# A change to a kernel

A Trainium2 kernel in raw Bass. Each change is traced through the code before it is run; then its result is given, and at the end why.

## The inputs

From the reference program:

~~~python
D_MODEL = 1024
BATCH = 1
SEQ = 512
DEPTH = 2
D_MIX = D_MODEL
HG_HEADS = 4
HG_DK = 128
HG_DV = 128
HG_W = HG_HEADS * HG_DV
HG_CHUNK = 64
NSA_HEADS = 8
NSA_KV_HEADS = 2
NSA_DH = 64
NSA_G = NSA_HEADS // NSA_KV_HEADS
NSA_W = NSA_HEADS * NSA_DH
KV_W = NSA_KV_HEADS * NSA_DH
CMP_BLOCK = 32
CMP_STRIDE = 16
CMP_HIDDEN = 128
SLC_BLOCK = 64
SLC_TOPK = 16
SLC_Q_BLOCK = 64
WINDOW = 512
Q_BLOCK = 128
FORCE_SCORE = 1e4
ROPE_THETA = 500000.0
ROPE_DIM = NSA_DH // 4
PLE_DIM = 256
RMS_EPS = 1e-6
IN_SPLITS = (HG_W,) * 5 + (NSA_W,) + (KV_W,) * 6 + (3 * NSA_HEADS, NSA_W)
IN_COLS = 5 * HG_W + NSA_W + 6 * KV_W + 3 * NSA_HEADS + NSA_W
N_MIXERS = 3
MEM_LEN = 256
DA_HEADS = 8
DA_HEAD_DIM = 64
DA_QBLOCK = 128
ROPE_THETA_2 = 10000.0
POOL_WINDOWS = (2, 4, 8, 16)
POOL_GROUPS = len(POOL_WINDOWS)
POOL_GROUP_DIM = D_MODEL // POOL_GROUPS
RET_HEADS = 4
RET_QK_DIM = D_MODEL // RET_HEADS
RET_V_DIM = 2 * RET_QK_DIM
RET_CHUNK = 128
XA_HEADS = 4
D_FF = 2816
LN_EPS = 1e-5
def setup_inputs(seed=0):
    out = dict(first_inputs(seed))
    for name, value in second_inputs(seed + 1).items():
        if name != "x":
            out[name + "_2"] = value
    return out
def setup_inputs(seed=0):
    import zlib
    import numpy as np
    out = dict(_drawn_inputs(seed))
    spreads = {}
    factors = {'norm_g': 2.875,
     'hgrn_onorm_g': 6.525,
     'nsa_qnorm_g': 8.0,
     'nsa_knorm_g': 8.0,
     'cmp_pe': 6.379,
     'ple_norm_g': 7.566,
     'da_lam_k_2': 2.735,
     'da_subln_g_2': 23.909,
     'pool_b_2': 4.067,
     'pool_scale_2': 25.389}
    for name, (base, spread) in spreads.items():
        noise = np.random.default_rng([zlib.crc32(name.encode()), seed]).standard_normal(out[name].shape)
        drawn = base * np.exp(spread * noise) if base else spread * noise
        out[name] = __import__('jax').numpy.asarray(drawn.astype(out[name].dtype))
    for name, factor in factors.items():
        out[name] = (out[name] * factor).astype(out[name].dtype)
    return out
~~~

## The kernel

This version passes the check below. Parts that the changes do not touch are left out, as marked.

~~~python
from contextlib import ExitStack
import numpy as np
import concourse.bass as bass
from concourse import mybir
P = 128
T = 512
TT = T // P
D = 1024
KC = D // P
DEPTH = 2
NF = 22
MEM = 256
MT = MEM // P
NH = 8
# ... lines 15 to 35 left out
NEG = -1e30
# ... lines 37 to 47 left out
COL2, NPRM2 = columns([("ln_g", DEPTH * 4 * KC), ("ln_b", DEPTH * 4 * KC), ("subln", 1), ("pool_b", KC),
                       ("pool_s", KC), ("lam_q", 2), ("lam_k", 2), ("inv", 1), ("cnt", 64)])
NPRM = max(NPRM1, NPRM2)
CC, NCONST = columns([("mean", P), ("ident", P), ("block", P), ("e64", 32), ("e128", 32), ("rot", P)])
COUNTS = {
    "sumsq": dict(sq=KC, s2=KC - 2),
    "rms": dict(stat=1, act_stat=1, var=1, v=KC, xh=KC, xl=KC),
    "ln": dict(stat=2, act_stat=2, var=1, v=KC, xh=KC, xl=KC, hn=KC),
    "split": dict(xh=KC, xl=KC),
    "front": dict(slab=36, prod=36, took=2, ev_a=ACT_TOOK[-1], ev_v=DVE_TOOK[-1], kk=8, blocks=32, cmp_p=5, cmp_a=5,
                  cmp_v=3, lvl_k=4 * (LEVELS - 2), lvl_v=4 * LEVELS, lvl_p=4 * LEVELS, lbs=2, ax=12, hpv=4, ob=4,
                  gst=10, gsq=10, gvar=2, gact=2, grs=2, gbc=10, gused=10, rot=6, roped=6, xcos=6,
                  sil=1, ca_p=1, ca_v=2, ca_a=4, ca_t=1),
    "nsa": dict(qk=24, ex=64, mx=24, pn=24, tr=48, pt=48, pv=8, oe=4, yg=4, yh=4),
    "w_out": dict(slab=8, prod=4, took=4, r=KC // 2, sq=KC // 2, s2=KC - 2, s1=1, e2=1),
# ... lines 63 to 69 stand in the diff
    "xa_project": dict(slab=24, prod=16, took=10),
    "xa": dict(qk=16, ex=16, mx=16, pn=16, tr=16, pt=16, pv=4, oe=8),
    "xa_rest": dict(slab=8, prod=4, took=4),
    "pool": dict(slab=16, prod=12, took=6, pl=KC, plp=4, plz=KC, ple=KC, r=KC, sq=KC, s2=KC - 2),
    "split_memory": dict(msplit=2),
}
def plan():
# ... lines 77 to 81 left out
    for l in range(DEPTH):
        order += [("ffn_in", l, 0), ("ffn_out", l, 0), ("ln", l, 0)]
        if l == 0:
            order += [("da_prep", l, 0), ("da_project", l, 0), ("da", l, 0),
                      ("da_norm", l, 0), ("w_out", l, 1)]
# ... lines 87 to 91 left out
    now, stages = dict.fromkeys(sorted(keys), 0), []
    for kind, layer, which in order:
        add = dict(COUNTS[kind])
        if kind == "ln" and (layer, which) == (1, 3):
            add["xh"] = add["xl"] = add["hn"] = 0
        if kind == "ln" and (layer, which) == (1, 0):
            add["xh"] = add["xl"] = 0
        if kind == "da_norm":
            add["xh"] = add["xl"] = KC
        if kind == "pg" and layer == 1:
            add["sq"] = add["s2"] = 0
        if kind == "w_out" and which == 0:
            add["s1"] = 0
        before = stages[-1]["kind"] if stages else None
        stages.append(dict(kind=kind, layer=layer, which=which, before=before, pooled=before == "pool",
                           own_sq=before in ("sumsq", "pg", "pool"), **now))
        for k, n in add.items():
            now[k] = now.get(k, 0) + n
    return stages, now
class Steps:
# ... lines 112 to 117 left out
    def loop(self, trips, per):
# ... lines 119 to 121 left out
                self.reg = i * per
            yield i
        assert self.n - start == per, self.n - start
        self.reg = None
# ... lines 126 to 132 stand in the diff
    stages, total = plan()
    n_slabs = total["slab"]
    assert n_slabs == slabs.shape[0] and n_slabs % 4 == 0, (n_slabs, slabs.shape)
    ctx = ExitStack()
    with ctx:
# ... lines 138 to 155 left out
        tb = keep("tb", [P, 2, T])
# ... lines 157 to 174 left out
        xh, xl = keep("xh", [P, KC, T], f32r), keep("xl", [P, KC, T], f32r)
# ... lines 176 to 185 left out
        (dq, dk, dv, drop, dspr, dpa) = views([
            ("dq", [P, KC, T], f32), ("dk", [P, KC, T], f32), ("dv", [P, TT, D], f32),
            ("drop", [P, 2, T], f32), ("dspr", [16, 8 * P], f32), ("dpa", [P, 2, 2, 1280], f32)])
# ... lines 189 to 223 left out
        def turning(j, o):
            return (tb if j % 2 == 0 else sq)[:, o, :]
        bank = [ctx.enter_context(nc.psum_tensor(f"bank{i}", [P, T], f32)) for i in range(8)]
# ... lines 227 to 229 left out
        rot_m = cst[:, CC["rot"]:CC["rot"] + P]
# ... lines 231 to 261 left out
        prod = sem("prod")
        took_a, took_v = sem("took_a"), sem("took_v")
        loaded, params_in, side_in, block2_in, mem_in = (sem(n) for n in ("loaded", "params_in", "side_in",
# ... lines 265 to 268 left out
        S = {k: sem("s_" + k) for k in total if k not in ("slab", "prod", "took")}
# ... lines 270 to 272 left out
        def _(sp):
            for c in range(KC):
                sp.dma_start(h[:, c, :], x_t[c * P:(c + 1) * P, :]).then_inc(x_in[c], 16)
            for n in range(RING):
                sp.dma_start(raw[:, n, :], slabs[n]).then_inc(raw_in[n], 16)
# ... lines 278 to 291 left out
        def _(pool):
# ... lines 293 to 302 left out
            def norm(st):
                for c in range(KC):
                    pool.wait_ge(S["xh"], st["xh"] + c + 1)
                    if st["kind"] == "ln":
                        pool.wait_ge(S["hn"], st["hn"] + c + 1)
                    nc.gpsimd.tensor_tensor(xl[:, c, :], h[:, c, :] if st["kind"] == "ln" else tb[:, c % 2, :],
                                            xh[:, c, :], A.subtract).then_inc(S["xl"], 1)
# ... lines 310 to 314 left out
            def cosines(st, n, ready, x, table):
                for j in range(n):
                    if ready:
                        pool.wait_ge(S[ready], st[ready] + j + 1)
                    if j >= 2:
                        pool.wait_ge(S["roped"], st["roped"] + j - 1)
                    nc.gpsimd.tensor_tensor(sq[:, j % 2, :], x(j), table[:, 0, :], A.mult).then_inc(S["xcos"], 1)
            def front(st):
# ... lines 323 to 329 left out
                def cosine(j):
                    pool.wait_ge(S["gused"], st["gused"] + j + 1)
                    if j >= 2:
                        pool.wait_ge(S["roped"], st["roped"] + j - 1)
                    nc.gpsimd.tensor_tensor(sq[:, j % 2, :], proj[:, NORMED[j], :], rop[:, 0, :], A.mult
                                            ).then_inc(S["xcos"], 1)
# ... lines 336 to 384 left out
        def _(pe):
# ... lines 386 to 399 left out
            def part(dst, terms, first, last):
# ... lines 401 to 403 left out
                for i, (fixed, moving) in enumerate(terms):
                    for n, c in enumerate(cols):
                        out = nc.tensor.matmul(dst[:, c], fixed, moving[:, c], start=first and i + n == 0,
                                               stop=last and i == len(terms) - 1 and n == len(cols) - 1)
                return out
            def pair(slab, kind, act_h, act_l, w, high_in=None, low_in=None):
                banks = [bank[2 * kind + o][:, 0:w] for o in range(2)]
                for k in range(KC if low_in is None else KC + 1):
                    if low_in is None:
                        if high_in is not None:
                            high_in(k)
                        for o in range(2):
                            a, b = tile_of(slab + o, k)
                            last = passes(banks[o], a, b, act_h[:, k, :], act_l[:, k, :], k == 0, k == KC - 1)
                        continue
                    if k < KC:
                        high_in(k)
                        for o in range(2):
                            a, b = tile_of(slab + o, k)
                            part(banks[o], ((a, act_h[:, k, :]), (b, act_h[:, k, :])), k == 0, False)
                    if k:
                        low_in(k - 1)
                        for o in range(2):
                            a, _ = tile_of(slab + o, k - 1)
                            last = part(banks[o], ((a, act_l[:, k - 1, :]),), False, k == KC)
                return last
            def products(st, slab, ticket, step, pairs, split_base, act_h=xh, act_l=xl, w=T, resumed=False):
                if not resumed:
                    pe.wait_ge(took_a, ticket)
                    pe.wait_ge(took_v, ticket)
                def high_in(k):
                    pe.wait_ge(S["xh"], split_base + k + 1)
                def low_in(k):
                    pe.wait_ge(S["xl"], split_base + k + 1)
                def two(i):
                    for j in range(2):
                        pe.wait_ge(w_low, i * 4 + (slab + 2 * j + 2))
                        if ticket + j > 0:
                            pe.wait_ge(took_a, i * 2 + (ticket + j - 1))
                            pe.wait_ge(took_v, i * 2 + (ticket + j - 1))
                        two_steps = (high_in, low_in) if split_base is not None and j == 0 else ()
                        pair(slab + 2 * j, j, act_h, act_l, w, *two_steps).then_inc(prod, 1)
                if pairs == 2:
                    two(0)
# ... lines 448 to 458 stand in the diff
                    if split_base is not None:
                        steps = [(2 * s, False), (2 * s + 1, False), (2 * s, True), (2 * s + 1, True)]
                    for c, low in steps:
                        if split_base is not None:
                            pe.wait_ge(S["xl" if low else "xh"], split_base + c + 1)
                        k = c % 2
                        b_h, b_l = wh[:, n, k * 512:k * 512 + w], wl[:, n, k * 512:k * 512 + w]
                        for t in range(tiles):
                            ts = slice(t * P, (t + 1) * P)
                            terms = ((act_l[:, c, ts], b_h),) if low else ((act_h[:, c, ts], b_h), (act_h[:, c, ts], b_l))
                            last = part(bank[banks + t][:, 0:w], terms, c == 0 and not low, c == KC - 1 and low)
                    last.then_inc(prod, 1)
# ... lines 471 to 496 left out
            def front(st):
                token_major(st["slab"], st["took"], 4, xh, xl, TT, T, st["xl"] - KC)
                token_major(st["slab"] + 4, st["took"], 0, xh, xl, TT, VG, None)
# ... lines 500 to 571 left out
                def turn(j):
                    pe.wait_ge(S["gused"], st["gused"] + j + 1)
                    if j >= 2:
                        pe.wait_ge(S["roped"], st["roped"] + j - 1)
                    nc.tensor.matmul(bank[j % 2][:], rot_m, proj[:, NORMED[j], :], start=True, stop=True
                                     ).then_inc(S["rot"], 1)
# ... lines 578 to 621 left out
                for t in range(TT):
                    for hd in range(NH):
# ... lines 624 to 630 left out
                for j in range(4):
                    square_sums(6, 4, j, "e128")
# ... lines 633 to 644 left out
            def group_stats(st, n, name, spread_m):
                for j in range(n):
                    pe.wait_ge(S["gsq"], st["gsq"] + j + 1)
                    nc.tensor.matmul(bank[0][0:16, :], group_m(name, j), sq[:, j % 2, :], start=(j == 0),
                                     stop=(j == n - 1)).then_inc(S["gst"], 1)
                pe.wait_ge(S["grs"], st["grs"] + 1)
                for j in range(n):
                    if j >= 2:
# ... lines 653 to 663 stand in the diff
                    pe.wait_ge(S["pn"], st["pn"] + g + 1)
                    if g >= 2:
                        pe.wait_ge(S["pt"], st["pt"] + g - 1)
                    for k in range(dst_tiles(t)):
                        last = nc.tensor.transpose(bank[4 + t % 2][:, k * P:(k + 1) * P], src(t, k), ident)
                    last.then_inc(S["tr"], 1)
            def nsa(st):
                pe.wait_ge(S["roped"], st["roped"])
# ... lines 672 to 685 left out
                def turn(u, i):
# ... lines 687 to 690 left out
                    for n, head in enumerate(two_heads):
# ... lines 692 to 696 left out
                def values_unit(u):
                    pair_, br = u // 2, u % 2
                    o = bank[6 + pair_ % 2]
                    if br == 0:
                        if pair_ >= 2:
                            pe.wait_ge(S["oe"], st["oe"] + pair_ - 1)
# ... lines 703 to 736 left out
            def pg(st):
# ... lines 738 to 747 left out
                for j in range(4):
# ... lines 749 to 752 left out
                    two_steps = (lambda k: pe.wait_ge(S["xh"], st["xh"] - KC + k + 1),
                                 lambda k: pe.wait_ge(S["xl"], st["xl"] - KC + k + 1)) if j == 0 else ()
                    last = pair(st["slab"] + 2 * j, j % 2, xh, xl, T, *two_steps)
# ... lines 756 to 761 left out
            def ffn_in(st):
                products(st, st["slab"], st["took"], st["prod"], NF, st["xl"] - KC)
# ... lines 764 to 786 left out
                        a, b = tile_of(st["slab"] + k, o)
                        last = passes(bank[o][:], a, b, hh[:, k, :], hl[:, k, :], False, k == NF - 1)
                    if o % 2:
                        last.then_inc(prod, 1)
# ... lines 791 to 818 stand in the diff
                pe.wait_ge(took_v, st["took"])
                pe.wait_ge(S["dp_v"], st["dp_v"])
                nc.tensor.matmul(bank[6][:, 0:2], mean_m, lam[:, 0:2], start=True, stop=True).then_inc(S["dp_p"], 1)
                pe.wait_ge(S["roped"], st["roped"])
                def score_step(u, i):
# ... lines 824 to 826 left out
                    for t in STEPS[i]:
                        for c in range(2):
                            r = slice(64 * c, 64 * c + 64)
                            nc.tensor.matmul(score_home(u, t, c), dq[r, u, t * P:(t + 1) * P], dk[r, u, 0:(t + 1) * P],
# ... lines 831 to 847 left out
                for u in range(NH):
                    more = u + 1 < NH
# ... lines 850 to 862 left out
            def values(hd, st):
                pe.wait_ge(S["pt"], st["pt"] + 4 * hd + 4)
                if hd >= 2:
                    pe.wait_ge(S["oe"], st["oe"] + hd - 1)
# ... lines 867 to 876 left out
            def xa(st):
                tiles_left = 0 if st["layer"] else 2
                pe.wait_ge(took_a, st["took"] - tiles_left)
                pe.wait_ge(took_v, st["took"] - tiles_left)
# ... lines 881 to 888 left out
                def values_of(hd):
                    pe.wait_ge(S["pt"], st["pt"] + 4 * hd + 4)
                    if hd:
                        pe.wait_ge(S["oe"], st["oe"] + 2 * hd)
# ... lines 893 to 909 left out
            def pool_mix(st):
# ... lines 911 to 953 left out
                token_major(st["slab"] + 8, st["took"] + 4, 4, mh, ml, MT, T, None)
                statistics(2)
                statistics(3)
                token_major(st["slab"] + 12, st["took"] + 5, 4, mh, ml, MT, T, None)
                for c in range(4, KC):
                    statistics(c)
            def xa_rest(st):
                products(st, st["slab"], st["took"], st["prod"], 4, st["xl"] - KC)
            pe.wait_ge(consts_made, 3)
# ... lines 963 to 969 stand in the diff
        @blk.scalar
        def _(act):
            step = Steps(act, act_steps)
# ... lines 973 to 1011 left out
            def norm(st):
                last_one = st["kind"] == "ln" and (st["layer"], st["which"]) == (1, 3)
                b_mean, b_var, b_y = stat_banks(st)
                act.wait_ge(S["stat"], st["stat"] + 1)
# ... lines 1016 to 1022 stand in the diff
                    high(st["slab"] - 1 + RING)
                act.wait_ge(S["var"], st["var"] + 1)
                nc.scalar.activation(b_y, sq[:, 0, :], F.Abs_reciprocal_sqrt).then_inc(S["act_stat"], 1)
                for c in range(KC):
# ... lines 1027 to 1030 left out
                    if st["kind"] == "rms":
                        nc.scalar.copy(xh[:, c, :], v).then_inc(S["xh"], 1)
                    else:
# ... lines 1034 to 1038 left out
                        else:
                            nc.scalar.activation(xh[:, c, :], v, F.Identity, bias=b).then_inc(S["xh"], 1)
                            nc.scalar.activation(h[:, c, :], v, F.Identity, bias=b).then_inc(S["hn"], 1)
            def split_of(st, chunk):
                for c in range(KC):
                    nc.scalar.copy(xh[:, c, :], chunk(c)).then_inc(S["xh"], 1)
            def split(st):
                if st["which"] == 0:
                    act.wait_ge(S["oe"], st["oe"])
# ... lines 1048 to 1050 left out
                elif st["which"] == 1:
                    for c in range(KC):
                        act.wait_ge(S["r"], st["r"] - KC + c + 1)
                        nc.scalar.copy(xh[:, c, :], h[:, c, :]).then_inc(S["xh"], 1)
# ... lines 1055 to 1057 left out
                else:
                    act.wait_ge(S["oe"], st["oe"])
                    split_of(st, lambda c: xq[:, c, :])
            def copy_pairs(st, slab, ticket, step0, pairs, dst, w=T):
# ... lines 1062 to 1079 left out
            def front(st):
                act.wait_ge(S["xl"], st["xl"])
                act.wait_ge(S["v"], st["v"])
                act.dma_start(w1v[:], w1[st["layer"], 1]).then_inc(side_in, 16)
                copy_tiles(st["slab"], st["prod"], 4, TT, vt[:], T)
                copy_tiles(st["slab"] + 4, st["prod"] + 4, 0, TT, vgt[:], VG)
# ... lines 1086 to 1088 left out
                nc.scalar.activation(lbt[:, 1, :], lbt[:, 2, :], F.Sigmoid, scale=-1.0).then_inc(S["lbs"], 1)
                def chunk(j):
# ... lines 1091 to 1093 left out
                    if j < 4:
                        nc.scalar.activation(hk[:, j, :], b, F.Sigmoid, scale=-1.0).then_inc(S["ev_a"], 1)
# ... lines 1096 to 1182 left out
                act.dma_start(side[:], pp_w[st["layer"]]).then_inc(side_in, 16)
                act.dma_start(pin[:, 0:2, :], p_t[st["layer"]]).then_inc(side_in, 16)
# ... lines 1185 to 1195 left out
                nc.scalar.activation(sg[:], sg[:], F.Exp, scale=0.125).then_inc(S["ca_a"], 1)
                act.wait_ge(S["roped"], st["roped"] + 6)
# ... lines 1198 to 1223 left out
            def exp(st, unit, t, scale, buf, w):
                act.wait_ge(S["mx"], st["mx"] + 4 * unit + t + 1)
                nc.scalar.activation(buf, bank[t][:, 0:w], F.Exp, bias=small[:, 1, unit % 2, t:t + 1],
                                     scale=scale, accum_out=small[:, 2, unit % 2, t:t + 1]).then_inc(S["ex"], 1)
# ... lines 1228 to 1234 left out
            def nsa(st):
# ... lines 1236 to 1248 left out
                def turned(u, i):
# ... lines 1250 to 1255 left out
                    dst = ptt[:, u % 2, a:a + n, 0:t + 1, t * P:(t + 1) * P]
                    if n == 1:
                        src, dst = src[:, 0], dst[:, 0]
                    nc.scalar.copy(dst, src).then_inc(S["pt"], 1)
# ... lines 1260 to 1279 left out
            def pg(st):
# ... lines 1281 to 1298 left out
                if st["layer"] == 0:
                    high(st["slab"] + 7 + RING)
                    act.dma_start(side[:], w1[1, 0]).then_inc(w1k_in, 16)
                else:
                    act.dma_start(prm[:, 0:NPRM2], prm2).then_inc(side_in, 16)
# ... lines 1304 to 1330 left out
            def da_prep(st):
                table(F.Sin)
                act.wait_ge(S["dp_v"], st["dp_v"] + 2)
                nc.scalar.activation(drop[:, 1, :], tb[:, 0, :], F.Sin).then_inc(S["dp_a"], 1)
# ... lines 1335 to 1344 stand in the diff
            def da(st):
                table(F.Exp)
                act.wait_ge(S["dp_p"], st["dp_p"])
                nc.scalar.activation(lam[:, 0:2], bank[6][:, 0:2], F.Exp, scale=float(D)).then_inc(S["dp_a"], 1)
                def exps(u, i):
                    if u >= NH:
# ... lines 1351 to 1368 left out
                def out_head(hd):
                    act.wait_ge(S["pv"], st["pv"] + hd + 1)
                    nc.scalar.copy(dq[:, hd, :], bank[6 + hd % 2][:]).then_inc(S["oe"], 1)
                for i in range(3):
                    exps(0, i)
                for u in range(NH):
# ... lines 1375 to 1383 left out
                out_head(NH - 1)
            def da_norm(st):
                act.wait_ge(S["oe"], st["oe"])
                group_squares(st, [dq[:, j, :] for j in range(NH)])
                group_rstd(st)
                for c in range(KC):
                    act.wait_ge(S["gused"], st["gused"] + c + 1)
                    nc.scalar.copy(xh[:, c, :], dq[:, c, :]).then_inc(S["xh"], 1)
# ... lines 1392 to 1395 left out
                    copy_tiles(st["slab"] + 16 + 4 * half, st["prod"] + 8 + 4 * half, 4 + 2 * half, MT,
                               xv[:, :, 512 * half:512 * half + 512], T)
# ... lines 1398 to 1482 left out
        def _(dve):
# ... lines 1484 to 1493 left out
            def add_squares(st, c, sem_, value):
                dve.wait_ge(sem_, value)
                if c < KC - 2:
                    V.tensor_tensor(s2, s2, sq[:, c % 2, :], A.add).then_inc(S["s2"], 1)
# ... lines 1498 to 1502 left out
            def lower(st, c, src):
                dve.wait_ge(S["xh"], st["xh"] + c + 1)
                V.tensor_tensor(xl[:, c, :], src, xh[:, c, :], A.subtract).then_inc(S["xl"], 1)
                dve.wait_ge(S["xl"], st["xl"] + c + 1)
            def norm(st):
# ... lines 1508 to 1511 left out
                if ln:
# ... lines 1513 to 1520 left out
                    V.tensor_scalar(var, b_var, 0.0, eps, A.max, A.add).then_inc(S["var"], 1)
                    step(V.tensor_tensor(sg[:, 0, :], h[:, 0, :], b_mean, A.subtract))
                    dve.wait_ge(S["act_stat"], st["act_stat"] + 2)
                else:
                    dve.wait_ge(S["stat"], st["stat"] + 1)
                    V.tensor_scalar(var, b_var, RMS_EPS, None, A.add).then_inc(S["var"], 1)
# ... lines 1527 to 1531 left out
                for c in range(KC):
# ... lines 1533 to 1541 left out
                    else:
                        g = par(COL1, "norm_g" if st["which"] == 0 else "ple_g", st["layer"] * KC + c)
                        src = h[:, c, :]
                        if c >= 2:
                            dve.wait_ge(S["xl"], st["xl"] + c - 1)
# ... lines 1547 to 1551 left out
                elif not last_one:
                    dve.wait_ge(S["xl"], st["xl"] + KC)
# ... lines 1554 to 1569 left out
            def group_rstd(st, n, eps):
                dve.wait_ge(S["gst"], st["gst"] + n)
                V.tensor_scalar(s2[0:16, :], bank[0][0:16, :], eps, None, A.add).then_inc(S["gvar"], 1)
# ... lines 1573 to 1575 left out
            def front(st):
                copy_tiles(st["prod"], 4, TT, vt[:], T)
                copy_tiles(st["prod"] + 4, 0, TT, vgt[:], VG)
# ... lines 1579 to 1581 left out
                def rows_var(nth, n):
                    dve.wait_ge(S["gst"], st["gst"] + n)
                    V.tensor_scalar(s2[0:16, :], bank[6][0:16, :], RMS_EPS, None, A.add).then_inc(S["gvar"], 1)
# ... lines 1585 to 1637 left out
                V.tensor_scalar(ksm[:, 1, 0:n], bank[7][:, 320:320 + n], RMS_EPS, None, A.add).then_inc(S["cmp_v"], 1)
# ... lines 1639 to 1655 left out
                def turn(j):
                    dve.wait_ge(S["rot"], st["rot"] + j + 1)
# ... lines 1658 to 1660 left out
                    if j < 4:
                        V.tensor_tensor(proj[:, HQ + j, :], x, m, A.add).then_inc(S["roped"], 1)
# ... lines 1663 to 1670 left out
                    last.then_inc(S["roped"], 1)
# ... lines 1672 to 1710 left out
            def nsa(st):
                def out_pair(j):
                    dve.wait_ge(S["pv"], st["pv"] + 2 * j + 2)
                    V.tensor_tensor(proj[:, NZ + j, :], bank[6 + j % 2][:], proj[:, NZ + j, :], A.mult
                                    ).then_inc(S["oe"], 1)
# ... lines 1716 to 1758 left out
            def residual(st, j, a, banks, ln):
# ... lines 1760 to 1769 left out
                if j == 3:
                    dve.wait_ge(S["sq"], st["sq"] + 4)
                    dve.wait_ge(took_a, st["took"] + 4)
                    V.tensor_tensor(sq[:, 1, :], last_even_square(st["kind"]), sq[:, 1, :], A.add).then_inc(S["e2"], 1)
# ... lines 1774 to 1795 left out
            def pg(st):
                if st["layer"] == 0:
                    clear_sums(False)
                for j in range(4):
# ... lines 1800 to 1808 left out
                    for o in range(2):
                        c = 2 * j + o
                        V.tensor_tensor(h[:, c, :], h[:, c, :], tb[:, o, :], A.add).then_inc(S["r"], 1)
# ... lines 1812 to 1822 left out
                        V.tensor_tensor(flat(hl[:, bass.ds(i * 2 + j, 1), :]), tb[:, j, :],
                                        flat(hh[:, bass.ds(i * 2 + j, 1), :]), A.subtract).then_inc(S["hl"], 1)
            def da_prep(st):
# ... lines 1826 to 1832 stand in the diff
                step(V.tensor_scalar(k, ang, float(1 / (2 * np.pi)), None, A.mult))
                step(V.tensor_scalar(k, k, ROUND, None, A.add))
                step(V.tensor_scalar(k, k, ROUND, None, A.subtract))
                parts = (6.28125, 0.0019340515136718750, 2 * np.pi - 6.28125 - 0.0019340515136718750)
                src = ang
                for p in parts:
                    step(V.scalar_tensor_tensor(out=r, in0=k, scalar=-float(p), in1=src, op0=A.mult, op1=A.add))
                    src = r
                r2 = tb[:, 1, :]
                step(V.tensor_scalar(r2, r, float(np.pi / 2), None, A.add))
                V.tensor_scalar(r, r, PI, -PI, A.min, A.max).then_inc(S["dp_v"], 1)
                step(V.tensor_scalar(k, r2, float(np.pi), None, A.is_gt))
                step(V.scalar_tensor_tensor(out=r2, in0=k, scalar=-float(2 * np.pi), in1=r2, op0=A.mult, op1=A.add))
# ... lines 1846 to 1871 stand in the diff
                def peaks(u, i):
                    if u >= NH:
                        return
# ... lines 1875 to 1881 left out
                def mix(u, i):
                    if u >= NH:
# ... lines 1884 to 1893 left out
                    for t in STEPS[i]:
                        e, p0, p1 = entry(t, 1), da_cols(u, 0, t), da_cols(u, 1, t)
                        V.scalar_tensor_tensor(out=p1, in0=p1, scalar=small[:, 3, u % 2, e:e + 1], in1=p0, op0=A.mult,
                                               op1=A.add).then_inc(S["pn"], 1)
                for i in range(2):
                    peaks(0, i)
                dve.wait_ge(S["dp_a"], st["dp_a"])
# ... lines 1901 to 1905 left out
                for u in range(NH):
# ... lines 1907 to 1912 left out
            def da_norm(st):
                dve.wait_ge(S["oe"], st["oe"])
# ... lines 1915 to 1926 left out
                    copy_tiles(st["prod"] + 8 + 4 * half, 4 + 2 * half, MT, xv[:, :, 512 * half:512 * half + 512], T)
            def xa_rest(st):
                copy_pairs(st["prod"], 4, xq)
            def xa(st):
                def out_head(hd):
                    dve.wait_ge(S["pv"], st["pv"] + hd + 1)
                    for c in range(2):
                        V.tensor_copy(xq[:, 2 * hd + c, :], bank[6 + c][:]).then_inc(S["oe"], 1)
# ... lines 1935 to 1946 left out
            def pool_mix(st):
                step(V.memset(padded[:, :, 0:16], 0.0))
                step(V.tensor_tensor(scaled_b[:], par(COL2, "pool_b", 0, KC), par(COL2, "pool_s", 0, KC), A.mult))
                def average(g):
                    for o in range(2):
# ... lines 1952 to 1954 left out
                        for k in range(g + 1):
                            dst = padded[:, 2 + k % 2, :]
# ... lines 1957 to 1984 left out
            does = dict(sumsq=sumsq, rms=norm, ln=norm, split=split, front=front, nsa=nsa, w_out=w_out, pg=pg, ffn_in=ffn_in,
                        ffn_out=ffn_out, da_prep=da_prep, da_project=da_project, da=da,
                        da_norm=da_norm, xa_project=xa_project, xa=xa, pool=pool_mix, xa_rest=xa_rest)
# ... lines 1988 to 1990 left out
def shape_constants():
    eye = np.eye(P, dtype=np.float32)
    group = np.arange(P) // 64
    e64, e128 = np.zeros((P, 32), np.float32), np.zeros((P, 32), np.float32)
    e64[:, 14], e64[:, 15] = (group == 0) / 64, (group == 1) / 64
    e128[:, 14:16] = 1 / 128
    block = (group[:, None] == group[None, :]).astype(np.float32) / 64
    def rotation(half, width):
        r = np.zeros((P, P), np.float32)
        for m in range(P):
            d = m % 64
            if d < half:
                r[m + half, m] = -1
            elif d < width:
                r[m - half, m] = 1
        return r
    consts = np.concatenate([np.full((P, P), 1 / D, np.float32), eye, block, e64, e128, rotation(8, 16)], 1)
    inv = np.float32(500000.0) ** (-np.arange(0, 16, 2, dtype=np.float32) / np.float32(16))
    ang = np.arange(T, dtype=np.float32)[None, :] * inv[:, None].astype(np.float32)
    rope = np.zeros((P, 2, T), np.float32)
    rope[:, 0] = 1
    for m in range(P):
        if m % 64 < 16:
            rope[m, 0], rope[m, 1] = np.cos(ang[m % 8]), np.sin(ang[m % 8])
    s, t = np.arange(P)[:, None], np.arange(P)[None, :]
    masks = [s == t] + [(s // (2 * m) == t // (2 * m)) & (s % (2 * m) < m) & (t % (2 * m) >= m)
                        for m in (1, 2, 4, 8, 16, 32, 64)]
    masks = np.stack(masks, 1).astype(np.int32)
    tok = np.arange(TT)[None, :, None] * P + np.arange(P)[:, None, None]
    seen = (np.arange(32)[None, None, :] * 16 + 31 <= tok)
    cmp_tab = np.stack([seen.astype(np.float32), np.where(seen, 0, NEG).astype(np.float32)], 1)
    spread = np.zeros((16, 8, P), np.float32)
    for j in range(8):
        spread[2 * j, j, 0:64] = 1
        spread[2 * j + 1, j, 64:P] = 1
    causal = np.where(t <= s, 0, NEG).astype(np.float32)
# ... lines 2027 to 2033 stand in the diff
    def chunk(w, c0):
        slabs.append(w[:, c0:c0 + P].reshape(KC, P, P).transpose(1, 0, 2).reshape(P, D))
    def tokens(w):
        for q in range(4):
            slabs.append(w[256 * q:256 * q + 256].reshape(2, P, 512).transpose(1, 0, 2).reshape(P, D))
    def ffn(l, i):
# ... lines 2040 to 2042 left out
        for f in range(NF):
            slabs.append(ffn_w_out[l, i, f * P:(f + 1) * P])
    for l in range(DEPTH):
        w = w_in[l]
        tokens(w[:, 1024:1536])
        tokens(np.concatenate([w[:, 3456:3584], w[:, 3712:3840], w[:, 3840:3864],
                               np.zeros((D, 512 - VG), w.dtype)], 1))
# ... lines 2050 to 2087 left out
    return np.ascontiguousarray(np.stack(slabs))
def by_chunk(v):
    return np.ascontiguousarray(v.reshape(-1, P).T)
def kernel(x, p, norm_g, w_in, hgrn_lb, hgrn_onorm_g, nsa_qnorm_g, nsa_knorm_g, cmp_pe, cmp_w1, cmp_w2,
# ... lines 2092 to 2096 left out
    (x, p, norm_g, w_in, hgrn_lb, hgrn_onorm_g, nsa_qnorm_g, nsa_knorm_g, cmp_pe, cmp_w1, cmp_w2, w_out, ple_norm_g,
     w_pg, w_pp, mem_2, positions_2, ffn_w_in_2, ffn_w_out_2, ln_g_2, ln_b_2, da_w_qkv_2, da_w_o_2, da_lam_q_2,
     da_lam_k_2, da_subln_g_2, pool_w_2, pool_b_2, pool_scale_2, xa_wq_2, xa_wkv_2, xa_wo_2) = (
        np.asarray(a) for a in (
# ... lines 2101 to 2103 left out
    const = shape_constants()
    def twice(v):
        return np.concatenate([v.T, v.T], 0)
    def padded(v):
        return np.concatenate([v.T, np.zeros((64, v.shape[0]), v.dtype)], 0)
    prm1 = np.concatenate([
# ... lines 2110 to 2112 left out
    prm2 = np.concatenate([
        by_chunk(ln_g_2), by_chunk(ln_b_2), by_chunk(da_subln_g_2), by_chunk(pool_b_2), by_chunk(pool_scale_2),
        padded(da_lam_q_2[0]), padded(da_lam_k_2[0]), const["inv"], const["cnt"]], 1)
    arrays = dict(
# ... lines 2117 to 2123 stand in the diff
        p_t=p[:, 0].reshape(DEPTH, T, 2, P).transpose(0, 3, 2, 1),
        pool_w=pool_w_2[0].reshape(4, 2, P, 2, P).transpose(2, 0, 3, 1, 4).reshape(P, 16, P),
        mem_t=mem_2[0].reshape(MEM, KC, P).transpose(2, 1, 0),
        positions=positions_2)
    arrays = {"in_" + k: np.ascontiguousarray(v) for k, v in arrays.items()}
# ... lines 2129 to 2132 left out
    program(nc, out=out, **args)
    r = run_bass_kernel_spmd(nc, [arrays], core_ids=[0])
    return np.ascontiguousarray(r.results[0]["out"].T)[None]
~~~

## The check

Each version is built for the chip and then run in the instruction-level simulator with its race detector on. The run must end, and the outputs must be finite and agree with the reference within bounds. A version can fail by a data race, a semaphore race, a deadlock, NaN or inf, wrong values, a read of memory that it has not written, or a refusal by the build. The simulator fills memory that was never written with NaN and refuses most reads of bytes that still belong to an earlier tile.

## Change 1, to the kernel above

~~~diff
--- before.py
+++ after.py
@@ -63,7 +63,7 @@
     "pg": dict(slab=8, prod=4, took=4, gates=1, r=KC, sq=KC, s2=KC - 2),
     "ffn_in": dict(slab=2 * NF, prod=NF, took=NF, hh=NF, hv=NF, hl=NF),
     "ffn_out": dict(slab=NF, prod=NF - TAIL + 4, took=4, r=KC // 2, sq=KC // 2, s2=KC - 2, s1=1, e2=1),
-    "da_project": dict(slab=24, prod=16, took=2, rin=32, rot=16, roped=16),
+    "da_project": dict(slab=24, prod=16, took=2, rin=16, rcp=16, roped=16),
     "da_prep": dict(dp_v=3, dp_a=3, dp_p=1),
     "da": dict(qk=24, ex=64, mx=24, pn=32, tr=32, pt=32, pv=8, oe=8),
     "da_norm": dict(gst=8, gsq=8, gvar=1, gact=1, grs=1, gbc=8, gused=8),
@@ -126,7 +126,7 @@
         self.n = start + per * trips
 def flat(ap):
     return ap.rearrange("p o n -> p (o n)")
-def program(nc, x_t, slabs, prm1, prm2, consts, rot2, rope, masks, cmp_tab, spread, causal, w1, pp_w, p_t,
+def program(nc, x_t, slabs, prm1, prm2, consts, rope, masks, cmp_tab, spread, causal, w1, pp_w, p_t,
             pool_w, mem_t, positions, out):
     f32, f32r, bf16, i32 = mybir.dt.float32, mybir.dt.float32r, mybir.dt.bfloat16, mybir.dt.int32
     A, F, AX = mybir.AluOpType, mybir.ActivationFunctionType, mybir.AxisListType.X
@@ -448,11 +448,10 @@
                 else:
                     with pe.Fori(0, pairs // 2) as i:
                         two(i)
-            def token_major(slab, ticket, banks, act_h, act_l, tiles, w, split_base, between=lambda s: None):
+            def token_major(slab, ticket, banks, act_h, act_l, tiles, w, split_base):
                 pe.wait_ge(took_a, ticket)
                 pe.wait_ge(took_v, ticket)
                 for s in range(4):
-                    between(s)
                     pe.wait_ge(w_low, slab + s + 1)
                     n = (slab + s) % RING
                     steps = [(2 * s, False), (2 * s, True), (2 * s + 1, False), (2 * s + 1, True)]
@@ -653,11 +652,6 @@
                         pe.wait_ge(S["gused"], st["gused"] + j - 1)
                     nc.tensor.matmul(bank[2 + j % 2][:], spread_m[:, j * P:(j + 1) * P], s1[0:16, :],
                                      start=True, stop=True).then_inc(S["gbc"], 1)
-            def rotate(st, chunks):
-                for j, ap in enumerate(chunks):
-                    if j >= 2:
-                        pe.wait_ge(S["roped"], st["roped"] + j - 1)
-                    nc.tensor.matmul(bank[j % 2][:], rot_m, ap, start=True, stop=True).then_inc(S["rot"], 1)
             def transposes(st, unit, src, dst_tiles, tiles):
                 for t in tiles:
                     g = 4 * unit + t
@@ -791,28 +785,17 @@
             def da_project(st):
                 pe.wait_ge(took_a, st["took"])
                 pe.wait_ge(took_v, st["took"])
-                def rotate_pair(j):
-                    pe.wait_ge(block2_in, 16 * 3)
-                    for o in range(2):
-                        pe.wait_ge(S["rin"], st["rin"] + 4 * j + 2 * o + 2)
-                        if j >= 2:
-                            pe.wait_ge(S["roped"], st["roped"] + 2 * (j - 2) + o + 1)
-                        nc.tensor.matmul(bank[o if j == KC - 1 else 4 + 2 * (j % 2) + o][:], rot_m, turning(j, o),
-                                         start=True, stop=True).then_inc(S["rot"], 1)
                 for j in range(KC):
                     pe.wait_ge(w_low, st["slab"] + 2 * j + 2)
                     if j >= 2:
-                        pe.wait_ge(S["rin"], st["rin"] + 4 * (j - 2) + 4)
-                    if j == 0:
-                        steps = (lambda k: pe.wait_ge(S["xh"], st["xh"] - KC + k + 1),
-                                 lambda k: pe.wait_ge(S["xl"], st["xl"] - KC + k + 1))
-                    else:
-                        steps = (lambda k: rotate_pair(j - 1) if k == 4 else None,)
+                        pe.wait_ge(S["rin"], st["rin"] + 2 * (j - 2) + 2)
+                        pe.wait_ge(S["rcp"], st["rcp"] + 2 * (j - 2) + 2)
+                    steps = (lambda k: pe.wait_ge(S["xh"], st["xh"] - KC + k + 1),
+                             lambda k: pe.wait_ge(S["xl"], st["xl"] - KC + k + 1)) if j == 0 else ()
                     pair(st["slab"] + 2 * j, j % 2, xh, xl, T, *steps).then_inc(prod, 1)
-                pe.wait_ge(S["roped"], st["roped"] + 14)
-                token_major(st["slab"] + 16, st["took"], 4, xh, xl, TT, T, None,
-                            lambda s: rotate_pair(KC - 1) if s == 2 else None)
-                pe.wait_ge(S["roped"], st["roped"] + 16)
+                token_major(st["slab"] + 16, st["took"], 4, xh, xl, TT, T, None)
+                pe.wait_ge(S["rin"], st["rin"] + 16)
+                pe.wait_ge(S["rcp"], st["rcp"] + 16)
                 token_major(st["slab"] + 20, st["took"], 0, xh, xl, TT, T, None)
             def da(st):
                 pe.wait_ge(took_a, st["took"])
@@ -963,7 +946,8 @@
             does = dict(rms=rms, ln=rms, front=front, nsa=nsa, w_out=w_out, pg=pg, ffn_in=ffn_in, ffn_out=ffn_out,
                         da_project=da_project, da=da, xa_project=xa_project,
                         xa=xa, pool=pool_mix, xa_rest=xa_rest,
-                        da_norm=lambda st: (pe.wait_ge(S["oe"], st["oe"]), group_stats(st, NH, "e128", dspr)))
+                        da_norm=lambda st: (pe.wait_ge(S["oe"], st["oe"]), pe.wait_ge(block2_in, 16 * 2),
+                                            group_stats(st, NH, "e128", dspr)))
             for st in stages:
                 if st["kind"] in does:
                     does[st["kind"]](st)
@@ -1016,7 +1000,6 @@
                 if (st["kind"], st["layer"], st["which"]) == ("ln", 0, 0):
                     act.dma_start(dpos[:], positions.broadcast_to([P, T])).then_inc(block2_in, 16)
                     act.dma_start(dspr[:], spread).then_inc(block2_in, 16)
-                    act.dma_start(rot_m, rot2).then_inc(block2_in, 16)
                 if st["kind"] == "ln":
                     nc.scalar.activation(sg[:, 0, :], b_mean, F.Square).then_inc(S["act_stat"], 1)
                 if st["before"] == "ffn_out":
@@ -1335,10 +1318,21 @@
                 act.wait_ge(S["dp_v"], st["dp_v"] + 3)
                 nc.scalar.activation(drop[:, 0, :], tb[:, 1, :], F.Sin).then_inc(S["dp_a"], 1)
             def da_project(st):
+                def swapped(j, o):
+                    if j >= 2:
+                        act.wait_ge(S["roped"], st["roped"] + 2 * (j - 2) + (1 if o else 2))
+                    b, scale = bank[2 * (j % 2) + o], 0.125 if 2 * j + o < KC else 1.0
+                    for q in range(0, P, 64):
+                        nc.scalar.activation(turning(j, o)[q:q + 32, :], b[q + 32:q + 64, :], F.Copy, scale=-scale)
+                        last = nc.scalar.activation(turning(j, o)[q + 32:q + 64, :], b[q:q + 32, :], F.Copy, scale=scale)
+                    last.then_inc(S["rcp"], 1)
                 for j in range(KC):
                     act.wait_ge(prod, st["prod"] + j + 1)
                     high(st["slab"] + 2 * j + RING)
                     high(st["slab"] + 2 * j + RING + 1)
+                    swapped(j, 1)
+                    act.wait_ge(S["rin"], st["rin"] + 2 * j + 1)
+                    swapped(j, 0)
                 for half in range(2):
                     copy_tiles(st["slab"] + 16 + 4 * half, st["prod"] + 8 + 4 * half, 4 - 4 * half, TT,
                                dv[:, :, 512 * half:512 * half + 512], T)
@@ -1826,7 +1820,7 @@
                 V.tensor_tensor(lam[:, 0:2], par(COL2, "lam_q", 0, 2), par(COL2, "lam_k", 0, 2), A.mult
                                 ).then_inc(S["dp_v"], 1)
                 step(V.tensor_scalar(par(COL2, "subln"), par(COL2, "subln"), 1.0 - LAM_INIT, None, A.mult))
-                dve.wait_ge(block2_in, 16 * 3)
+                dve.wait_ge(block2_in, 16 * 2)
                 ang, k, r = sg[:, 0, :], sg[:, 1, :], tb[:, 0, :]
                 step(V.tensor_copy(ang, dpos[:]))
                 step(V.tensor_scalar(ang, ang, par(COL2, "inv"), None, A.mult))
@@ -1846,26 +1840,25 @@
                 V.tensor_scalar(r2, r2, PI, -PI, A.min, A.max).then_inc(S["dp_v"], 1)
                 dve.wait_ge(S["dp_a"], st["dp_a"] + 2)
             def da_project(st):
-                def roped(j):
-                    for o in range(2):
-                        c = 2 * j + o
-                        dst = (dq if c < KC else dk)[:, c % KC, :]
-                        dve.wait_ge(S["rot"], st["rot"] + c + 1)
-                        V.tensor_tensor(dst, dst, bank[o if j == KC - 1 else 4 + 2 * (j % 2) + o][:], A.add
-                                        ).then_inc(S["roped"], 1)
+                def home(c):
+                    return (dq if c < KC else dk)[:, c % KC, :]
+                def cosine(j, o):
+                    c = 2 * j + o
+                    V.scalar_tensor_tensor(out=home(c), in0=bank[2 * (j % 2) + o][:], scalar=0.125 if c < KC else 1.0,
+                                           in1=drop[:, 0, :], op0=A.mult, op1=A.mult).then_inc(S["rin"], 1)
+                def roped(j, o):
+                    c = 2 * j + o
+                    step(V.tensor_tensor(turning(j, o), turning(j, o), drop[:, 1, :], A.mult))
+                    dve.wait_ge(S["rin"], st["rin"] + 2 * j + 1 + o)
+                    V.tensor_tensor(home(c), home(c), turning(j, o), A.add).then_inc(S["roped"], 1)
                 for j in range(KC):
-                    if j:
-                        roped(j - 1)
                     dve.wait_ge(prod, st["prod"] + j + 1)
-                    for o in range(2):
-                        c, b = 2 * j + o, bank[2 * (j % 2) + o][:]
-                        scale = 0.125 if c < KC else 1.0
-                        V.scalar_tensor_tensor(out=turning(j, o), in0=b, scalar=scale, in1=drop[:, 1, :], op0=A.mult,
-                                               op1=A.mult).then_inc(S["rin"], 1)
-                        V.scalar_tensor_tensor(out=(dq if c < KC else dk)[:, c % KC, :], in0=b, scalar=scale,
-                                               in1=drop[:, 0, :], op0=A.mult, op1=A.mult).then_inc(S["rin"], 1)
-                    dve.wait_ge(S["rin"], st["rin"] + 4 * j + 4)
-                roped(KC - 1)
+                    cosine(j, 0)
+                    dve.wait_ge(S["rcp"], st["rcp"] + 2 * j + 1)
+                    cosine(j, 1)
+                    roped(j, 1)
+                    dve.wait_ge(S["rcp"], st["rcp"] + 2 * j + 2)
+                    roped(j, 0)
                 for half in range(2):
                     copy_tiles(st["prod"] + 8 + 4 * half, 4 - 4 * half, TT, dv[:, :, 512 * half:512 * half + 512], T)
             def da(st):
@@ -2027,7 +2020,7 @@
     inv2 = (1.0 / (np.float32(10000.0) ** (np.arange(0, 64, 2, dtype=np.float32) / np.float32(64)))).astype(np.float32)
     cnt = np.stack([1.0 / np.minimum(np.arange(16) + 1, 2 ** (g + 1)) for g in range(4)]).astype(np.float32)
     return dict(consts=consts, rope=rope, masks=masks, cmp_tab=cmp_tab, spread=spread.reshape(16, 8 * P),
-                causal=causal, rot2=rotation(32, 64), inv=inv2[np.arange(P) % 32][:, None],
+                causal=causal, inv=inv2[np.arange(P) % 32][:, None],
                 cnt=np.tile(cnt.reshape(1, 64), (P, 1)))
 def weight_slabs(w_in, w_out, w_pg, ffn_w_in, ffn_w_out, da_w_qkv, da_w_o, xa_wq, xa_wkv, xa_wo):
     slabs = []
@@ -2117,7 +2110,7 @@
         x_t=x[0].T,
         slabs=weight_slabs(w_in, w_out, w_pg, ffn_w_in_2, ffn_w_out_2, da_w_qkv_2, da_w_o_2, xa_wq_2, xa_wkv_2,
                            xa_wo_2),
-        prm1=prm1, prm2=prm2, consts=const["consts"], rot2=const["rot2"], rope=const["rope"],
+        prm1=prm1, prm2=prm2, consts=const["consts"], rope=const["rope"],
         masks=const["masks"], cmp_tab=const["cmp_tab"], spread=const["spread"], causal=const["causal"],
         w1=cmp_w1.reshape(DEPTH, 2, 16, P, P).transpose(0, 1, 3, 2, 4),
         pp_w=w_pp.reshape(DEPTH, 2, P, KC, P).transpose(0, 2, 3, 1, 4).reshape(DEPTH, P, 16, P),
~~~

### Trace

1. The diff, in order.
- `COUNTS["da_project"]`: `rin` 32→16, `rot=16` dropped, `rcp=16` added, `roped` stays 16.
- `program` loses `rot2`; so do `shape_constants` and the arrays.
- `token_major` loses `between`; the uncalled `rotate` goes.
- PE `da_project`: rotation matmuls removed (banks 4 to 7, and 0/1 for the last pair); waits on `rin` and `rcp` replace those on `rin` and `roped`.
- PE `da_norm`: new wait `block2_in` ≥ 32.
- ACT `norm`: third DMA on `block2_in` removed.
- ACT `da_project`: `swapped` copies PSUM quarters into `turning(j, o)` (tb or sq).
- DVE `da_prep`: waits for 32 instead of 48.
- DVE `da_project`: `cosine` and `roped` rewritten.

2. Counts. Is every total met? `cosine` runs twice per j for 8 trips: 16 increments of `rin`. `swapped` does `last.then_inc(S["rcp"], 1)` twice per j: 16. `roped` runs twice per j: 16. The later `st["roped"]` in `da` includes all 16. `S = {k: sem("s_" + k) for k in total ...}` creates `rcp`, because `plan` starts `now` from `dict.fromkeys(sorted(keys), 0)`. `rot` still exists through `front` (6), and `da_project` no longer adds to it. One more semaphore is a small growth.

3. Arithmetic. Does the copy equal the old matmul? `rotation(32, 64)` has `r[m + 32, m] = -1` for d < 32 and `r[m - 32, m] = 1` above, so the output row m is -x[m+32] or x[m-32]. `swapped` for q = 0 puts `b[32:64]` times -scale in rows 0 to 31 and `b[0:32]` times scale in rows 32 to 63; q = 64 repeats this for 96:128 and 64:96. Signs agree. The old order multiplied by sine before the rotation, the new one after. The frequencies are `inv2[np.arange(P) % 32]`, so rows m and m±32 hold the same sine, and the two orders commute. The scale 0.125 for c < 8 is the same in both terms. The values stand.

4. Is the ACT operand legal? ScalarE may read and write fp32 PSUM and write SBUF; all starts are 0, 32, 64 or 96 with 32 partitions. Input and output start in different quadrants; the quadrant hazard that the Trainium skill describes concerns VectorE instructions with two SBUF inputs. The skill's ScalarE page gives ACTIVATE as func(scale·in + bias), so Copy with a constant scale fits. On DVE, `cosine` has one PSUM and one SBUF input; `roped` has two full-height SBUF inputs starting in the same quadrant.

5. PSUM banks, j = 0. DVE after `prod`+1 reads bank 0 (`cosine(0, 0)`, `rin` 1). ACT after the same ticket reads bank 1 (`swapped(0, 1)`, `rcp` 1). Can they meet in one bank? ACT waits `rin` ≥ 1 before reading bank 0, so DVE has finished with it. DVE waits `rcp` ≥ 1 before `cosine(0, 1)` reads bank 1, so ACT has finished with it. At j = 3: banks 2 and 3, ACT waits `rin` 7, DVE's increment for `cosine(3, 0)` is the 7th, and `rcp` 7 is `swapped(3, 1)`. At j = 7: `rin` 15 and `rcp` 15. Reads never overlap in a bank.

6. PE against readers. Pair j writes banks 2(j%2) and the next. For j = 2 it waits `rin` 2 and `rcp` 2, all reads of j = 0. For j = 7 it waits 12 on each, all reads of j = 5. The first `token_major` writes banks 4 to 7. The removed `roped`+14 wait protected them from rotation readers, which no longer exist. Earlier users of those banks include the norm stages; pair 0 waits for all eight `xh` and `xl`, beside the `took` waits. The second `token_major` writes banks 0 to 3 behind `rin` 16 and `rcp` 16, which covers j = 6 and j = 7. These banks close too.

7. The turning buffers. j = 0 writes tb, which ACT itself has just read for both Sin calls; DVE's last tb write is the `dp_v`+3 one, already awaited by ACT. j = 1 writes sq: its norm users precede the `xh` and `xl` completions that pair 0 consumed. For j = 2, `swapped(2, 1)` overwrites tb[:, 1]; it waits `roped` 1, and DVE issues `roped(0, 1)` first, so that increment is the o = 1 one. `swapped(2, 0)` waits `roped` 2. At j = 7 the waits are 11 and 12, the two of j = 5. The reversed order is matched by `(1 if o else 2)`.

8. Same-engine hazards on DVE. The in-place sine product is wrapped in `step`, the final sum then reads it. Does the sum also see `home(c)`? The wait is `rin` ≥ 2j+1+o: for o = 1 that is 2j+2, the second cosine; for o = 0 it is 2j+1, the first. Both are right. `drop` is complete through `dp_a`+2 at the end of `da_prep`.
The four ACT copies of one `swapped` touch disjoint quarters and share the last increment; the Trainium skill describes the ScalarE queue as strict FIFO and engine-attached updates as firing on completion. The fourth copy's increment therefore stands for the earlier ones.

9. Can the engines lock? At j, ACT needs `rin` 2j+1, which DVE gives after only `prod` j+1 and its work of j-1. DVE needs `rcp` 2j+1, which ACT gives before waiting on `rin`, after `high` and `roped` of j-2. The `high` calls keep their place after `prod` j+1, and PE's next pair asks only for j-1's readers at most two trips back. At j = 0 no `roped` wait exists. No cycle shows. `high`'s own body is left out.

10. `block2_in`. Two DMAs remain, dpos and dspr, 32 in all. DVE waits for the full 32 before dpos. Did the removed `rotate_pair` wait protect dspr on PE? Yes, and the new `pe.wait_ge(block2_in, 16 * 2)` before `group_stats` replaces it. A printed wait for 48 no longer exists.
`rot_m` is still made from `consts` for `front`; its overwrite has gone, which leaves the `front` matrix intact. The host names and `program` signature drop `rot2` together; the line building `args` is left out.

11. After the stage: `da` reads dq and dk behind `roped` at its full count, so every sum has landed. sq reuse by ACT in `da_norm` comes after `oe`, itself downstream of DVE's later work in `da`. No stale reader remains.

12. Forecast: no fault emerges. The riskiest new access is the sharing of one pair's two banks between ACT and DVE; `act.wait_ge(S["rin"], st["rin"] + 2 * j + 1)` and `dve.wait_ge(S["rcp"], st["rcp"] + 2 * j + 1)` close it. The buffer turnover closes by the `(1 if o else 2)` wait. A pass is expected.

Verdict before the run: it passes the check (chance of passing: 88 in 100).

### Result

The version failed with a data race.

~~~text
RaceCondition: Single-core race (core 0)
WRITE(tb) without proper synchronization with prior op READ(tb) which is Activation instruction #805, but this WRITE is only synchronized with Activation instructions through #803.
Prior Instruction I-16440 : ACT Activation wait:S[s_dp_v]>=3 out=[dt.float32@drop_set:[[1024, 128], [1, 512]]] in=[dt.float32@tb_set+512:[[1024, 128], [1, 512]], 0, 1, 0] func=ActivationFunctionType.Sin  update:S[s_dp_a]++1
Current Instruction I-16446 : ACT Activation out=[dt.float32@tb_set+512:[[1024, 32], [1, 512]]] in=[dt.float32@bank1_set+16384:[[512, 32], [1, 512]], 0, -0.125, 0] func=ActivationFunctionType.Copy 
~~~

## Trying a fix

The message puts a write of `tb` against Activation instruction #805, the second `Sin` of `da_prep`, which reads `tb[:, 1, :]` and increments `dp_a`. The writer, I-16446, is the first copy of `swapped(0, 1)`: bank 1, scale -0.125, 32 partitions. Both run on ScalarE, but queue order is not completion, and the writer is ordered only through #803. `dve.wait_ge(S["dp_a"], st["dp_a"] + 2)` holds VectorE alone; `prod` does not carry it back. The change set this off by making ScalarE write `turning(j, o)`. A repair can make ScalarE await both `Sin` increments before the pairs. `COUNTS` gives `da_prep` three of `dp_a`, the third made later in `da`, so the value here is `st["dp_a"] - 1`. From j = 2, the `roped` waits already order buffer reuse.

~~~diff
--- before.py
+++ after.py
@@ -1327,4 +1327,5 @@
                         last = nc.scalar.activation(turning(j, o)[q + 32:q + 64, :], b[q:q + 32, :], F.Copy, scale=scale)
                     last.then_inc(S["rcp"], 1)
+                act.wait_ge(S["dp_a"], st["dp_a"] - 1)
                 for j in range(KC):
                     act.wait_ge(prod, st["prod"] + j + 1)
~~~

The wait for two increments orders both `tb` reads before any copy. It cannot lock, since both `Sin` calls are already issued on ScalarE, and the third increment comes later from ScalarE itself, so the wait counts no uncertain increment. No total changes. The first use of `sq`, at j = 1, looks ordered through `xl` and `prod`. The remaining risk is a second race in later use of `tb` or `sq` in left-out lines. Chance of passing: 86 in 100.

The patched version passed the check.

The pass confirms that waiting for both `Sin` increments removes the reported race, and shows no second fault in the simulator; the patched version was not run on a chip. The patch cures the fault and keeps the whole change. The wait also stands before the first `prod` wait and the `high` calls, though it could stand just before `swapped(0, 1)`. The forecast on `sq` at j = 1 rests partly on left-out lines.

## Why change 1 failed

The rule comes from the message: an Activation instruction's write needs synchronization with a prior Activation instruction's read of the same bytes, even when one engine issues both. The printed PE waits behind `prod` for j = 0 are on earlier `took`, `w_low`, `xh` and `xl` counts, none on `dp_a`.

In the kernel before the change DVE wrote `turning`, after `dve.wait_ge(S["dp_a"], st["dp_a"] + 2)`.

Chip harm is unclear: the Trainium skill calls ScalarE's queue strict FIFO and says that back-to-back ACTIVATEs overlap by about 93 ns, but neither settles a write after a read.

The trace in hindsight. Step 7 went wrong. It noted "tb, which ACT itself has just read for both Sin calls" and then checked only DVE's last write to tb against `dp_v`+3. It took for granted that ACT's own earlier read needed no completed wait. `act.wait_ge(S["rin"], st["rin"] + 2 * j + 1)` comes only after `swapped(0, 1)`. That later wait does cover `swapped(0, 0)`: `rin` 1 comes from DVE, which has already waited for both Sin increments. The order of the two calls thus left only the o = 1 half exposed.

Step 12 repeats the fault of step 7: it says that the buffer turnover closes by the `(1 if o else 2)` wait, but that wait starts at j = 2 and does not order the first write of tb. The same step ranked the bank sharing of ACT and DVE as the riskiest access, yet that part stands unchanged in the patched version, which passed.

To carry over. When a change moves a buffer's writer to another engine, list the buffer's last readers on every engine, the new writer's own included, and trace the semaphore chain before the first write to the completion of each. This checker does not accept issue order on ScalarE for a write after a read between two Activation instructions.
